# A change to a kernel

A Trainium2 kernel in raw Bass. Each change is traced through the code before it is run; then its result is given, and at the end why.

## The inputs

From the reference program:

~~~python
D_MODEL = 1024
BATCH = 1
SEQ = 256
DEPTH = 1
A_HEADS = 8
A_HEAD_DIM = 64
A_WIDTH = A_HEADS * A_HEAD_DIM
MOBA_BLOCK = 256
MOBA_TOPK = 3
MOBA_Q_CHUNK = 32
REL_BUCKETS = 32
REL_MAX_DIST = 128
B_HEADS = 8
B_HEAD_DIM = 64
B_WIDTH = B_HEADS * B_HEAD_DIM
DECAY_LORA = 64
AAA_LORA = 64
GATE_LORA = 160
GN_EPS = 64e-5
COL_A = 3 * A_WIDTH
COL_B = 3 * B_WIDTH + DECAY_LORA + AAA_LORA + GATE_LORA
COL_G = 2 * D_MODEL
TOTAL_IN = COL_A + COL_B + COL_G
PEER_HEADS = 8
PEER_NKEYS = 128
PEER_EXPERTS = PEER_NKEYS * PEER_NKEYS
PEER_TOPK = 16
PEER_QDIM = 256
PEER_HALF = PEER_QDIM // 2
PEER_CHUNK = 128
RMS_EPS = 1e-6
NEG = -1e30
kernel_name = 'moba_rwkv7_peer_hybrid'
_drawn_inputs = setup_inputs
def setup_inputs(seed: int = 0) -> dict:
    key = jax.random.key(seed)
    ks = jax.random.split(key, 26)
    f32 = jnp.float32
    L = DEPTH
    def nrm(k, shape, scale):
        return jax.random.normal(k, shape, f32) * scale
    ratio = jnp.arange(B_WIDTH, dtype=f32) / (B_WIDTH - 1)
    return {
        'x': nrm(ks[0], (BATCH, SEQ, D_MODEL), 1.0),
        'norm1_g': 1.0 + nrm(ks[1], (L, D_MODEL), 0.02),
        'w_in': nrm(ks[2], (L, D_MODEL, TOTAL_IN), D_MODEL ** -0.5),
        'rwkv_mu': jax.random.uniform(ks[3], (L, COL_B), f32),
        'w0': (-6.5 + 5.0 * ratio ** 0.85)[None, :] + nrm(ks[4], (L, B_WIDTH), 0.1),
        'w_lora_up': nrm(ks[5], (L, DECAY_LORA, B_WIDTH), 0.1),
        'a0': nrm(ks[6], (L, B_WIDTH), 0.1),
        'a_lora_up': nrm(ks[7], (L, AAA_LORA, B_WIDTH), AAA_LORA ** -0.5),
        'g_lora_up': nrm(ks[8], (L, GATE_LORA, B_WIDTH), GATE_LORA ** -0.5),
        'k_k': 0.85 + nrm(ks[9], (L, B_WIDTH), 0.05),
        'k_a': 1.0 + nrm(ks[10], (L, B_WIDTH), 0.05),
        'r_k': nrm(ks[11], (L, B_HEADS, B_HEAD_DIM), 0.1),
        'lnx_g': 1.0 + nrm(ks[12], (L, B_WIDTH), 0.02),
        'lnx_b': nrm(ks[13], (L, B_WIDTH), 0.02),
        'w_proj_a': nrm(ks[14], (L, A_WIDTH, D_MODEL), A_WIDTH ** -0.5),
        'w_proj_b': nrm(ks[15], (L, B_WIDTH, D_MODEL), B_WIDTH ** -0.5),
        'w_out': nrm(ks[16], (L, D_MODEL, D_MODEL), D_MODEL ** -0.5),
        'norm2_g': 1.0 + nrm(ks[17], (L, D_MODEL), 0.02),
        'peer_wq': nrm(ks[18], (L, D_MODEL, PEER_HEADS * PEER_QDIM), D_MODEL ** -0.5),
        'peer_subkeys': nrm(ks[19], (L, PEER_HEADS, 2, PEER_NKEYS, PEER_HALF), PEER_HALF ** -0.5),
        'peer_u': nrm(ks[20], (L, PEER_EXPERTS, D_MODEL), D_MODEL ** -0.5),
        'peer_v': nrm(ks[21], (L, PEER_EXPERTS, D_MODEL), 0.5),
        'rel_bias': nrm(ks[22], (A_HEADS, REL_BUCKETS), 0.5),
        'normf_g': 1.0 + nrm(ks[23], (D_MODEL,), 0.02),
    }
def setup_inputs(seed=0):
    import zlib
    import numpy as np
    out = dict(_drawn_inputs(seed))
    spreads = {}
    factors = {'lnx_g': 2.976, 'lnx_b': 2.873, 'normf_g': 2.902}
    for name, (base, spread) in spreads.items():
        noise = np.random.default_rng([zlib.crc32(name.encode()), seed]).standard_normal(out[name].shape)
        drawn = base * np.exp(spread * noise) if base else spread * noise
        out[name] = jnp.asarray(drawn.astype(out[name].dtype))
    for name, factor in factors.items():
        out[name] = (out[name] * factor).astype(out[name].dtype)
    return out
~~~

## The kernel

This version passes the check below. Parts that the changes do not touch are left out, as marked.

~~~python
import math
from contextlib import ExitStack
import concourse.bass as bass
from concourse import mybir
F32 = mybir.dt.float32
F32R = mybir.dt.float32r
BF16 = mybir.dt.bfloat16
F16 = mybir.dt.float16
U32 = mybir.dt.uint32
ALU = mybir.AluOpType
ACT = mybir.ActivationFunctionType
AX_X = mybir.AxisListType.X
P = 128
T = 256
NT = T // P
D = 1024
KT = D // P
HEADS = 8
HD = 64
W = HEADS * HD
CT = W // P
LORA = 64
GLORA = 160
NMIX = 15
NB_GATE = 16
# ... lines 26 to 33 stand in the diff
RMS_EPS = 1e-6
GN_EPS = 64e-5
NEG = -1e30
LOWEST = -3.0e38
RAW = 4
# ... lines 39 to 42 left out
V_W0, V_A0, V_KK, V_KA, V_RK, V_LG, V_LB = 16, 20, 24, 28, 32, 36, 40
# ... lines 44 to 49 left out
def block_program(nc, x, w_in, w_proj, w_out, w_q, u_t, v_t, vecs, gain_row, lora_wa, lora_g, rel_bias_t, bucket_onehot,
                  consts, subkeys_t, out):
    with ExitStack() as ctx:
        def sb(name, shape, dt=F32):
            return ctx.enter_context(nc.sbuf_tensor(name, shape, dt))
        def sem(name):
            return ctx.enter_context(nc.semaphore(name))
# ... lines 57 to 59 left out
        xh = sb("xh", [P, KT, T], F32R)
        xl = sb("xl", [P, KT, T], F32R)
        raw_at = -(-nc.sbuf_base // 32) * 32
        raw = sb("raw", [P, RAW, D])
        lo = nc.alloc_sbuf_tensor_at("lo", [P, RAW, D], F32R, offset=raw_at)
        hi = sb("hi", [P, RAW, D], F32R)
# ... lines 66 to 79 left out
        small = sb("small", [P, 96])
        rms = small[:, 56:60]
        gn_eps = small[:, 60:61]
        PS = ctx.enter_context(nc.psum_tensor("PS", [P, 8, 512], F32))
        bias_dram = nc.dram_tensor("bias_rows", [HEADS, 512], F32, kind="Internal").ap()
        ident = con[:, C_ID:C_ID + P]
        centred = con[:, C_CEN:C_CEN + P]
        one = con[:, C_M4 + T - 1:C_M4 + T]
        blk = con[:, C_BLK:C_BLK + P]
# ... lines 89 to 92 left out
        def area(a, n, *shape):
            v = arena[:, a:a + n]
            if len(shape) == 2:
                return v.rearrange("p (a b) -> p a b", b=shape[1])
            if len(shape) == 3:
                return v.rearrange("p (a b c) -> p a b c", b=shape[1], c=shape[2])
            return v
# ... lines 100 to 107 left out
        oh = nc.alloc_sbuf_tensor_at("oh", [P, KT, T], F32R, offset=arena_at + 4 * 4096)
        ol = nc.alloc_sbuf_tensor_at("ol", [P, KT, T], F32R, offset=arena_at + 4 * 6144)
        R0 = 8192
# ... lines 111 to 117 stand in the diff
        PT01 = hot[:].rearrange("p a b c d -> p (a b c d)").rearrange("p (h k) -> p h k", h=HEADS)
        mixw, mixg = area(R0 + 21504, 256, 1, T), area(R0 + 21760, 512, 2, T)
        kB, vB, rB = area(R0 + 16384, 1024, CT, T), area(R0 + 17408, 1024, CT, T), area(R0 + 18432, 1024, CT, T)
        mix = [mixw[:, 0, :]] + [kB[:, c, :] for c in range(CT)] + [mixg[:, c, :] for c in range(2)]
        mix += [rB[:, c, :] for c in range(CT)] + [vB[:, c, :] for c in range(CT)]
# ... lines 123 to 126 left out
        lg1 = area(R0 + 23552, 512)
# ... lines 128 to 134 left out
        lw, aB = slot(8), slot(9)
        Lz = area(R0 + 10240, CT * 257, CT, 257)
        E = area(R0 + 11268, CT * 2 * 129, CT, 2, 129)
        EI, kk, k2 = (area(R0 + 12300 + 1024 * n, 1024, CT, T) for n in range(3))
        tmp, rk = area(R0 + 19456, 1024, CT, T), area(R0 + 20480, 1024, CT, T)
        mats = area(R0 + 8192, 8192, 16, 4, P)
        S8 = area(R0 + 16384, 1024, 8, P)
        W8 = area(R0 + 17408, 1024, 8, P)
        WT = area(R0 + 18432, 1024, 8, P)
        VT = [area(R0 + 19456, 1024, 8, P), area(R0 + 20480, 1024, 8, P)]
        P1 = area(R0 + 21504, 1024, 8, P)
        Gs = area(R0 + 22528, 512)
# ... lines 147 to 153 stand in the diff
        S = area(22528, 4096, 2, 16, P)
        tv = area(26624, 512, 2, 256)
        ti = area(27136, 512, 2, 256).bitcast(U32)
# ... lines 157 to 166 left out
        def query_reversed(a):
            return a.rearrange("p (n t) -> p n t", t=P)[:, :, ::-1]
# ... lines 169 to 187 left out
        lo_pool = sem("lo_made_by_gpsimd")
        unit_done = sem("unit_multiplied")
        act_evac = sem("act_evacuated")
        dve_evac = sem("dve_evacuated")
        dve_step = sem("dve_step")
# ... lines 193 to 196 left out
        xt_ps, xt_sb = sem("xt_ps"), sem("xt_sb")
        sq_made, ss_made, rms_ps, scaled = sem("sq_made"), sem("ss_made"), sem("rms_spread"), sem("scaled")
        xh_made, xl_dve, xl_pool = sem("xh_made"), sem("xl_made_by_vector"), sem("xl_made_by_gpsimd")
# ... lines 200 to 210 stand in the diff
        mix_made, lor_act, lor_ps, lor_sb, lor_g = (sem("mix_made"), sem("lora_act"), sem("lora_ps"), sem("lora_sb"),
                                                    sem("lora_g_sb"))
        mid_made, e_made, kk_sq, g_lor_ps = sem("mid_made"), sem("e_made"), sem("kk_sq"), sem("lora_g_ps")
        rkv_made, bon_ps, tok_ps, tok_sb = sem("rkv_made"), sem("bonus_ps"), sem("tok_ps"), sem("tok_sb")
# ... lines 215 to 217 left out
        turned_made = sem("turned_keys_made")
        xt_dve = sem("xt_made_by_vector")
        kept = sem("unchanged_columns_kept")
# ... lines 221 to 227 stand in the diff
                                               sem("square_sums_made"))
        subk_in, score_ps, score_sb = sem("subk_in"), sem("score_ps"), sem("score_sb")
        shift_made, exp_made, picks_made, picks_ps, picks_sb = (sem("shift_made"), sem("exp_made"), sem("picks_made"),
# ... lines 231 to 241 left out
        U_Q = U_OUT + KT
        U_U = U_Q + 2 * HEADS
        U_V = U_U + NKEYS
        def unit_bank(g):
            if g in MIX_AT:
# ... lines 247 to 253 stand in the diff
            def load(src, j):
                sp.dma_start(raw[:, j, :], src).then_inc(landed[j], 16)
            sp.dma_start(con[:, 0:C_M4], consts[:, 0:C_M4]).then_inc(const_in, 16)
            for n in range(NT):
# ... lines 258 to 262 left out
            sp.wait_ge(dve_step, REL_ROW)
            for dst, src in ((bonehot[0:33], bucket_onehot), (relb[0:32, 0:8], rel_bias_t), (lwa, lora_wa),
                             (lg0, lora_g[0:P]), (lg1[0:GLORA - P], lora_g[P:GLORA])):
                sp.dma_start(dst, src).then_inc(lora_in, 16)
            for g in range(RAW, U_PROJ):
                sp.wait_ge(unit_done, g - 3)
# ... lines 269 to 275 left out
                if 0 <= q < 4:
                    h0, qt = 4 * (q // 2), q % 2
                    src = bass.AP(bias_dram.tensor, 512 * h0 + T - P - qt * P, [[1, P], [512, 4], [1, P + P * qt]])
                    sp.dma_start(Sb[:, h0:h0 + 4, P * qt:P * qt + P + P * qt], src).then_inc(bias_in, 16)
            for g in range(U_PROJ, U_OUT):
                sp.wait_ge(unit_done, g - 3)
                load(w_proj[g - U_PROJ], g % 4)
            for g in range(U_OUT, U_Q):
                sp.wait_ge(unit_done, g - 3)
                load(w_out[g - U_OUT], g % 4)
            for g in range(U_Q, U_U):
                sp.wait_ge(unit_done, g - 3)
# ... lines 288 to 291 left out
            with sp.Fori(0, 32) as i:
                for j in range(RAW):
                    sp.wait_ge(unit_done, 4 * i + (U_U + j - 3))
# ... lines 295 to 310 left out
        def _(pe):
            mm = nc.tensor.matmul
# ... lines 313 to 315 left out
            def splits_ready(g, lo_sem, lo_count):
                pe.wait_ge(hi_made, g + 1)
                pe.wait_ge(lo_sem, lo_count)
# ... lines 319 to 333 left out
            def low_part_made(n):
                def wait(k):
                    if k < XL_POOL:
                        pe.wait_ge(xl_pool, XL_POOL * n + k + 1)
                    else:
                        pe.wait_ge(xl_dve, (KT - XL_POOL) * n + k - XL_POOL + 1)
                return wait
            pe.sem_inc(act_evac, 2)
# ... lines 342 to 344 left out
            for b in range(4):
                for c in range(4):
                    k, n = 2 * b + c // 2, c % 2
                    last = nc.tensor.transpose(PS[:, 4 + b, P * c:P * c + P], xin[:, n, P * k:P * k + P], ident)
                last.then_inc(xt_ps, 1)
# ... lines 350 to 356 stand in the diff
                    pe.wait_ge(act_evac, copied(before[-1]))
                product(PS[:, unit_bank(g), 0:T], g % 4, xh, xl, tile_ready=tile_ready).then_inc(unit_done, 1)
            def units(*gs):
                for g in gs:
                    in_unit(g)
            in_unit(0, low_part_made(0))
            pe.wait_ge(lora_in, 80)
            pe.wait_ge(dve_step, REL_ROW)
            mm(PS[0:8, 3, :], relb[0:33, 0:8], bonehot[0:33, :], start=True, stop=True).then_inc(rows_ps, 1)
            units(1, 2, 3, 4)
            pe.wait_ge(lor_act, 1)
            pe.wait_ge(rows_sb, 1)
            for c in range(CT):
                col, o = slice(P * c, P * c + P), slice(T * (c % 2), T * (c % 2) + T)
                b = 3 + 2 * (c // 2)
                mm(PS[:, b, o], lwa[0:LORA, col], mixw[0:LORA, 0, :], start=True, stop=True)
                last = mm(PS[:, b + 1, o], lwa[LORA:P, col], mixw[LORA:P, 0, :], start=True, stop=True)
# ... lines 374 to 410 stand in the diff
            for k in range(0, 16, 2):
                if k >= 4:
                    pe.wait_ge(mat_sb, k - 2)
                for half, src in ((0, kh), (T, bh)):
                    for m in (MAT_ORDER[k], MAT_ORDER[k + 1]):
                        n, b, c = chunk_head(m)
                        t = slice(P * n, P * n + P)
                        mm(PS[:, 4 + (k + b // HD) % 4, half:half + T], src[b:b + HD, c, t],
# ... lines 419 to 436 stand in the diff
            units(30)
            pe.wait_ge(sc_sb, HEADS)
            pe.wait_ge(act_evac, copied(30))
# ... lines 440 to 464 left out
            def p_turned(*heads):
                pe.wait_ge(vA_sb, 2)
# ... lines 467 to 508 left out
            for h in range(8):
                for n in range(NT):
                    m = 8 * n + h
                    _, b, c = chunk_head(m)
                    hs = slice(P * c + b, P * c + b + HD)
                    o = PS[b:b + HD, 6 + c // 2, T * (c % 2) + P * n:T * (c % 2) + P * n + P]
                    mm(o, vtok[:, n, hs], columns(mats[:, m, 1, :], m), start=True, stop=False)
                    last = mm(o, nSK[:, n, HD * h:HD * h + HD], columns(mats[:, m, 3, :], m), start=False, stop=(n == 0))
                    if n:
# ... lines 518 to 535 stand in the diff
            pe.wait_ge(oa_made, 2)
            for g in range(U_PROJ, U_OUT):
                k = g - U_PROJ
                splits_ready(g, lo_pool, g + 1 - LO_FIRST)
                if k >= 4:
                    pe.wait_ge(y_made, k - 3)
                product(PS[:, PROJ_BANKS[k % 4], 0:T], g % 4, oh, ol, 0, 4)
                if k == 0:
                    pe.wait_ge(ob_made, 2)
                product(PS[:, PROJ_BANKS[k % 4], T:2 * T], g % 4, oh, ol, 4, 8).then_inc(unit_done, 1)
            for g in range(U_OUT, U_Q):
                k = g - U_OUT
                splits_ready(g, lo_pool, g + 1 - LO_FIRST)
                if k >= 4:
                    pe.wait_ge(ql_made, k - 3)
                    pe.wait_ge(sq_made, k - 3)
                    pe.wait_ge(h_kept, k - 3)
                product(PS[:, OUT_BANKS[k % 4], 0:T], g % 4, xh, xl,
                        tile_ready=(lambda k: pe.wait_ge(y_made, k + 1)) if k == 0 else None).then_inc(unit_done, 1)
            def query_unit(i, j, tile_ready=None):
                splits_ready(4 * i + (U_Q + j), lo_dve, 4 * i + (U_Q + j + 1 + LO_DVE_Q))
                pe.wait_ge(act_evac, 4 * i + (ACT_IN + j + 1))
                product(PS[:, j % 2, 0:T], (U_Q + j) % 4, oh, ol, tile_ready=tile_ready).then_inc(unit_done, 1)
# ... lines 559 to 574 left out
            pe.wait_ge(act_evac, evacs + 2)
# ... lines 576 to 584 left out
            def expert_unit(i, j, tile_ready=None):
                splits_ready(4 * i + (U_U + j), lo_pool, 4 * i + (LO_POOL_IN + j + 1))
                product(PS[:, U_BANKS[j], 0:T], (U_U + j) % 4, xh, xl, tile_ready=tile_ready).then_inc(unit_done, 1)
# ... lines 588 to 633 left out
            with pe.Fori(0, NKEYS // 4) as i:
                for j in range(4):
# ... lines 636 to 646 left out
                    last.then_inc(unit_done, 1)
# ... lines 648 to 651 left out
        def _(act):
            def make_hi(G, j):
                act.wait_ge(landed[j], 16 * G + 16)
                nc.scalar.copy(hi[:, j, :], raw[:, j, :]).then_inc(hi_made, 1)
            def hi_ahead(base, i, j):
                make_hi(i + (base + j + 2) // 4, (base + j + 2) % 4)
            def rms_root(n):
                act.wait_ge(inv_made, n + 1)
                nc.scalar.activation(rms[:, 0:2], rms[:, 0:2], ACT.Sqrt).then_inc(root_made, 1)
            def operand_high(n, k0=0, k1=KT):
                for k in range(k0, k1):
                    act.wait_ge(scaled, KT * n + k + 1)
                    nc.scalar.copy(xh[:, k, :], xn[:, k, :]).then_inc(xh_made, 1)
# ... lines 665 to 673 left out
            def finished(g):
                hi_ahead(g, 0, 0)
                act.wait_ge(unit_done, g + 1)
                return PS[:, unit_bank(g), 0:T]
            def mix_evac(*gs):
                for i in gs:
                    nc.scalar.activation(mix[i], finished(MIX_AT[i]), ACT.Copy, scale=vec[:, V_KEEP + i:V_KEEP + i + 1]
# ... lines 681 to 692 stand in the diff
            def gate_copy(*gs):
                for g in gs:
                    nc.scalar.copy(gate(GATE_AT.index(g)), finished(g)).then_inc(act_evac, 1)
            act.wait_ge(keep_made, 1)
            mix_evac(0)
            act.wait_ge(rows_ps, 1)
            nc.scalar.copy(rowsb[0:HEADS, :], PS[0:HEADS, 3, :]).then_inc(rows_sb, 1)
            mix_evac(1)
            act.wait_ge(mix_made, 1)
            nc.scalar.activation(mixw[0:LORA, 0, :], mixw[0:LORA, 0, :], ACT.Tanh).then_inc(lor_act, 1)
            mix_evac(2, 3, 4)
            for c2 in range(2):
                act.wait_ge(lor_ps, c2 + 1)
                for dst, v0, b in ((lw, V_W0, 3), (aB, V_A0, 4)):
                    for c in (2 * c2, 2 * c2 + 1):
                        nc.scalar.activation(dst[:, c, :], PS[:, b + 2 * c2, T * (c % 2):T * (c % 2) + T], ACT.Sigmoid,
                                             bias=vec[:, v0 + c:v0 + c + 1]).then_inc(lor_sb, 1)
# ... lines 710 to 720 stand in the diff
                nc.scalar.copy(gB[:, 2 * b:2 * b + 2, :].rearrange("p a b -> p (a b)"), PS[:, 4 + b, :]).then_inc(lor_g, 1)
# ... lines 722 to 748 stand in the diff
                a, b = (0, P) if n == 0 else (P, P + T)
                nc.scalar.activation(Sb[:, h, a:b], Sb[:, h, a:b], ACT.Exp, bias=small[:, 8 * n + h:8 * n + h + 1],
                                     accum_out=small[:, 16 + 8 * n + h:17 + 8 * n + h]).then_inc(sc_exp, 1)
            for n in range(4 * len(LEVELS)):
                act.wait_ge(flip_ps, n + 1)
                q = n % 4
                nc.scalar.copy(W8[:, 2 * q:2 * q + 2, :].rearrange("p a b -> p (a b)"), PS[:, q, 0:T]).then_inc(flip_sb, 1)
                if 4 <= n < 20:
                    exponential((n - 4) % HEADS, (n - 4) // HEADS)
            def normalise(*heads):
                act.wait_ge(sum_inv, 1)
                for h in heads:
                    for n, a, b in ((0, 0, P), (1, P, P + T)):
                        nc.scalar.activation(Sb[:, h, a:b], Sb[:, h, a:b], ACT.Copy,
                                             scale=small[:, 16 + 8 * n + h:17 + 8 * n + h]).then_inc(p_made, 1)
            def p_columns(*heads):
                for h in heads:
                    act.wait_ge(pt_ps, h + 1)
                    nc.scalar.copy(PT01[:, h, :], PS[:, 6 + h % 2, 0:T]).then_inc(pt_sb, 1)
                    nc.scalar.copy(PT2[:, h, :], PS[:, 6 + h % 2, T:T + P]).then_inc(pt_sb, 1)
# ... lines 769 to 779 left out
            gate_evac(34)
            p_columns(6, 7)
            gate_evac(35)
# ... lines 783 to 795 stand in the diff
                nc.scalar.activation(rstd[:, 2 * b:2 * b + 2, :].rearrange("p a b -> p (a b)"), PS[:, 4 + b, :], ACT.Sqrt,
# ... lines 797 to 803 stand in the diff
            output_high(1)
            gate_copy(40, 41, 42)
            act.wait_ge(act_evac, copied(42))
            nc.scalar.activation(late_gates, late_gates, ACT.Sigmoid).then_inc(gates_bulk, 1)
            for g in range(U_PROJ, U_OUT):
# ... lines 809 to 811 left out
                nc.scalar.copy(xh[:, k, :], PS[:, PROJ_BANKS[k % 4], 0:T]).then_inc(yh_made, 1)
            for g in range(U_OUT, U_Q):
# ... lines 814 to 817 left out
                nc.scalar.activation(oh[:, k, :], h, ACT.Copy, scale=vec[:, V_N2 + k:V_N2 + k + 1]).then_inc(qh_made, 1)
                nc.scalar.copy(xT[:, k, :], h).then_inc(h_kept, 1)
            def query_evac(i, j):
                hi_ahead(U_Q, i, j)
                act.wait_ge(unit_done, 4 * i + (U_Q + j + 1))
                nc.scalar.copy(qT[:, 4 * i + j, :], PS[:, j % 2, 0:T]).then_inc(act_evac, 1)
# ... lines 824 to 835 left out
            act.wait_ge(xl_pool, 2 * XL_POOL)
            act.wait_ge(xl_dve, 2 * (KT - XL_POOL))
            for m in range(8):
                act.wait_ge(score_ps, m + 1)
                nc.scalar.activation(S[:, m // 4, 4 * (m % 4):4 * (m % 4) + 4, :].rearrange("p a b -> p (a b)"),
                                     PS[:, 4 + m % 4, :], ACT.Copy, scale=rms[:, m // 4:m // 4 + 1]).then_inc(score_sb, 1)
# ... lines 842 to 855 left out
            def low_one_hots(i, j):
                n = 4 * i + j
                act.wait_ge(hot_made, n + 1)
                for k in range(4):
                    last = nc.scalar.activation(oh1_low[:, j % 2, k, :], oh1[:, j % 2, k, :], ACT.Copy,
                                                scale=gt[:, bass.ds(16 * i + (4 * j + k), 1)])
# ... lines 862 to 901 left out
        def _(pool):
# ... lines 903 to 907 left out
            def operand_low(n):
                for k in range(XL_POOL):
                    pool.wait_ge(xh_made, KT * n + k + 1)
                    nc.gpsimd.tensor_tensor(xl[:, k, :], xn[:, k, :], xh[:, k, :].bitcast(F32),
                                            ALU.subtract).then_inc(xl_pool, 1)
# ... lines 913 to 930 left out
        def _(dve):
            steps = [0]
            def link(ins):
                steps[0] += 1
                ins.then_inc(dve_step, 1)
                dve.wait_ge(dve_step, steps[0])
# ... lines 937 to 942 left out
            def per_channel(a):
                return vec[:, a:a + 1]
            def rms_inverse(dst, src, inv):
                link(V.tensor_scalar(dst, src, 1.0 / D, RMS_EPS, ALU.mult, ALU.add))
                V.reciprocal(dst, dst).then_inc(inv, 1)
            def rms_scale(n, gain, bank, k0=0, k1=KT):
                dve.wait_ge(rms_ps, n + 1)
                for k in range(k0, k1):
                    V.scalar_tensor_tensor(out=xn[:, k, :], in0=xT[:, k, :], scalar=per_channel(gain + k),
                                           in1=PS[:, bank, 0:T], op0=ALU.mult, op1=ALU.mult).then_inc(scaled, 1)
            def operand_low(n):
# ... lines 954 to 961 stand in the diff
                              ).then_inc(xt_sb, 1)
            dve.wait_ge(ss_made, NT)
            rms_inverse(rms[:, 0:2], rms[:, 0:2], inv_made)
# ... lines 965 to 969 left out
            V.memset(gn_eps, GN_EPS).then_inc(eps_made, 1)
# ... lines 971 to 974 left out
            def mix_in(*gs):
                for g in gs:
                    dve.wait_ge(mix_half, g + 1)
                    V.scalar_tensor_tensor(out=mix[g][:, 1:T], in0=PS[:, unit_bank(MIX_AT[g]), 0:T - 1], scalar=per_channel(V_MU + g),
                                           in1=mix[g][:, 1:T], op0=ALU.mult, op1=ALU.add).then_inc(mix_made, 1)
# ... lines 980 to 982 left out
            V.memset(Lz[:, :, 0:1], 0.0)
            mix_in(1, 2, 3, 4)
            dve.wait_ge(mix_made, 5)
            for c in range(CT):
# ... lines 987 to 992 stand in the diff
                    dve.wait_ge(lor_sb, 4 * (c // 2) + c % 2 + 1)
                    last = V.tensor_tensor_scan(Lz[:, c, 1:T + 1], E[:, 0, 0:2, :].rearrange("p a b -> p (a b)")[:, 0:T],
                                                lw[:, c, :], 0.0, ALU.mult, ALU.add)
                return last
            decay = math.exp(-0.5)
            scan(0, 1)
            mix_in(7)
            link(scan(2, 3))
            mids = Lz[:, :, HD:HD + P + 1:P]
            V.tensor_scalar(small[:, 32:40].rearrange("p (c n) -> p c n", n=2), mids, decay, None, ALU.mult)
# ... lines 1003 to 1037 stand in the diff
            dve.wait_ge(rows_out, 16)
            dve.wait_ge(bon_ps, 1)
            dve.wait_ge(mix_made, NMIX)
# ... lines 1041 to 1045 left out
            dve.wait_ge(rkv_made, 2)
# ... lines 1047 to 1068 left out
            V.tensor_copy(turned[HD:P], KR[HD:P, :, 0, P:T][..., ::-1]).then_inc(turned_made, 1)
# ... lines 1070 to 1075 left out
            V.tensor_reduce(small[:, 0:8], Sb[:, :, 0:P], AX_X, ALU.max, negate=True).then_inc(sc_max, 1)
            V.tensor_reduce(small[:, 8:16], Sb[:, :, P:P + T], AX_X, ALU.max, negate=True).then_inc(sc_max, 1)
# ... lines 1078 to 1093 left out
            V.reciprocal(small[:, 16:32], small[:, 16:32]).then_inc(sum_inv, 1)
            for n in range(NT):
# ... lines 1096 to 1103 left out
                if n == 0:
                    dve.wait_ge(st_ps, 1)
                    for h in range(2):
                        rows = slice(HD * h, HD * h + HD)
                        V.tensor_tensor(ST[rows, h], PS[rows, 5, 0:CT * HD].rearrange("p (c i) -> p c i", i=HD),
                                        small[rows, 48:52].unsqueeze(2).to_broadcast([HD, CT, HD]),
                                        ALU.mult).then_inc(st_sb, 1)
            for c in range(CT):
# ... lines 1112 to 1128 stand in the diff
            for b in range(2):
                dve.wait_ge(gn_root, b + 1)
                last = V.reciprocal(rstd[:, 2 * b:2 * b + 2, :], rstd[:, 2 * b:2 * b + 2, :])
            link(last)
# ... lines 1133 to 1135 left out
            for b in range(2):
                V.tensor_tensor(half_bank(b), half_bank(b), bonus[:, 2 * b:2 * b + 2, :], ALU.add).then_inc(on_made, 1)
            for b in range(2):
                dve.wait_ge(oh_made, b + 1)
                V.tensor_tensor(ol[:, 4 + 2 * b:6 + 2 * b, :], half_bank(b), oh[:, 4 + 2 * b:6 + 2 * b, :].bitcast(F32),
                                ALU.subtract).then_inc(ob_made, 1)
# ... lines 1142 to 1145 left out
            dve.wait_ge(act_evac, 2 + ACT_IN)
            dve.wait_ge(gates_bulk, 2)
            for k in range(KT):
                pa, pb = PS[:, PROJ_BANKS[k % 4], 0:T], PS[:, PROJ_BANKS[k % 4], T:2 * T]
                dve.wait_ge(unit_done, U_PROJ + k + 1)
# ... lines 1151 to 1157 left out
            def query_low(k):
                dve.wait_ge(qh_made, k + 1)
                dve.wait_ge(h_kept, k + 1)
                V.scalar_tensor_tensor(out=ol[:, k, :], in0=PS[:, OUT_BANKS[k % 4], 0:T], scalar=per_channel(V_N2 + k),
                                       in1=oh[:, k, :].bitcast(F32), op0=ALU.mult, op1=ALU.subtract).then_inc(ql_made, 1)
# ... lines 1163 to 1166 left out
            for k in range(KT):
                h = PS[:, OUT_BANKS[k % 4], 0:T]
                dve.wait_ge(unit_done, U_OUT + k + 1)
# ... lines 1170 to 1270 left out
            def coefficients(i, j):
# ... lines 1272 to 1277 left out
                dve.wait_ge(act_evac, n + (2 + ACT_IN + 16 + HALF + 1))
# ... lines 1279 to 1284 left out
            dve.wait_ge(act_evac, 2 + ACT_IN + 16 + HALF)
# ... lines 1286 to 1307 left out
            for b in range(4):
                if b % 2 == 0:
                    dve.wait_ge(fin_root, b // 2 + 1)
                h = slice(512 * (b % 2), 512 * (b % 2) + 512)
# ... lines 1312 to 1322 stand in the diff
    return m // 8, HD * (m % 8 // 4), m % 4
def shape_constants(np):
    r = np.arange(P)
# ... lines 1326 to 1353 left out
def kernel(**inputs):
# ... lines 1355 to 1359 left out
    def units(w):
        n = w.shape[1] // P
        return _np.ascontiguousarray(w.reshape(KT, P, n, P).transpose(2, 1, 0, 3)).reshape(n, P, D)
# ... lines 1363 to 1369 left out
    w_all = _np.concatenate([w[:, lora], w[:, o + W:o + 2 * W], w[:, lora.stop:n_in], spare, w[:, o:o + W],
                             w[:, o + 2 * W:o + 3 * W], w[:, 0:o], w[:, n_in + 3 * P:]], axis=1)
    early = [w[:, n_in + P * k:n_in + P * k + P] for k in range(3)]
    w_all = _np.concatenate([w_all[:, 0:10 * P], early[0], w_all[:, 10 * P:11 * P], early[1], w_all[:, 11 * P:12 * P],
                             early[2], w_all[:, 12 * P:]], axis=1)
    m = i['rwkv_mu'][0]
    mu = _np.concatenate([m[3 * W:3 * W + 2 * LORA], m[W:2 * W], m[3 * W + 2 * LORA:], spare[0], m[0:W], m[2 * W:3 * W]])
    vecs = _np.concatenate([cols(a) for a in (
# ... lines 1378 to 1386 stand in the diff
        'u_units': i['peer_u'][0].reshape(NKEYS, NKEYS, KT, P).transpose(1, 3, 2, 0).reshape(NKEYS, P, D),
        'v_units': i['peer_v'][0].reshape(NKEYS, NKEYS, D).transpose(1, 0, 2),
        'vecs': vecs,
        'gain_row': i['normf_g'].reshape(1, D),
# ... lines 1391 to 1407 left out
~~~

## The check

Each version is built for the chip and then run in the instruction-level simulator with its race detector on. The run must end, and the outputs must be finite and agree with the reference within bounds. A version can fail by a data race, a semaphore race, a deadlock, NaN or inf, wrong values, a read of memory that it has not written, or a refusal by the build. The simulator fills memory that was never written with NaN and refuses most reads of bytes that still belong to an earlier tile. The race detector takes semaphore waits and drains, with what follows from them, as order. Queue order serves between TensorE's matmuls and transposes, except in the row-tile case below; on another engine it does not order a compute instruction's write after an earlier compute instruction's read, whatever the distance. It also counts as data races, when nothing orders them, two engines on one PSUM bank and 32-partition quadrant, reads included; two matmuls from different row tiles of one tiling mode into one bank and quadrant; and two Pool instructions in which different Q7 cores both read or both write the same 16 partitions, the cores being counted from each operand's start partition. A wait on an engine's compute instruction covers its earlier compute instructions. Most reads of SBUF or PSUM bytes last written under another tensor's name are refused, padding included.

## Change 1, to the kernel above

~~~diff
--- before.py
+++ after.py
@@ -26,8 +26,8 @@
 MIX_AT = [0, 1, 2, 3, 4, 5, 6, 7, 8, 9, 11, 13, 15, 16, 17]
 GATE_AT = [10, 12, 14] + list(range(30, 43))
 U_QKV = 18
-ACT_IN = 3 * CT + NB_GATE
-U_PROJ = NMIX + ACT_IN
+ACT_IN = 2 * CT + NB_GATE
+U_PROJ = NMIX + ACT_IN + CT
 LO_FIRST = 4
 NKEYS = 128
 TOPK = 16
@@ -111,7 +111,7 @@
         xin = area(R0 + 8192, 2048, NT, D)
         sq = area(R0 + 10240, 2048, KT, T)
         xn = area(R0 + 15360, 2048, KT, T)
-        qA, kA, vA = area(3072, 1024, CT, T), area(4096, 1024, CT, T), area(6144, 1024, CT, T)
+        qA, kA = area(3072, 1024, CT, T), area(4096, 1024, CT, T)
         Sb = area(0, 3072, HEADS, 384)
         vtokA = area(5120, 1024, NT, W)
         PT2 = area(7168, 1024, HEADS, P)
@@ -147,7 +147,8 @@
         nSK = area(R0 + 23040, 1024, 2, 512)
         ST = area(R0 + 24064, 512, 2, CT, HD)
         turned = area(R0 + 4096, 512, CT, P)
-        osb, rstd, osq = (area(R0 + 16384 + 1024 * n, 1024, CT, T) for n in range(3))
+        rstd, osq = area(R0 + 17408, 1024, CT, T), area(R0 + 18432, 1024, CT, T)
+        blk_rk = area(R0 + 15872, 512, CT, P)
         coef = area(0, P * T, P, T)
         qT = area(16384, 4096, 16, T)
         subk = area(20480, 2048, 16, P)
@@ -200,11 +201,11 @@
         inv_made, root_made = sem("inverse_made"), sem("root_made")
         kk_root, gn_root, kk_ps = sem("kk_root"), sem("gn_root"), sem("kk_sums")
         keep_made, mix_half, gates_bulk = sem("keep_made"), sem("mix_half"), sem("gates_bulk")
-        eps_made, osb_act, osq_made, on_made, oh_made = (sem("eps_made"), sem("o_sb_by_scalar"), sem("o_squared"),
+        eps_made, osq_made, on_made, oh_made = (sem("eps_made"), sem("o_squared"),
                                                          sem("o_normed"), sem("o_high_made"))
         lora_in = sem("lora_in")
         rows_ps, rows_sb, rows_out, bias_in = sem("rows_ps"), sem("rows_sb"), sem("rows_out"), sem("bias_in")
-        vA_ps, vA_sb = sem("vA_ps"), sem("vA_sb")
+        vA_sb = sem("vA_sb")
         sc_ps, sc_sb, sc_max, sc_exp, p_made = sem("sc_ps"), sem("sc_sb"), sem("sc_max"), sem("sc_exp"), sem("p_made")
         sum_inv = sem("sum_inverse")
         pt_ps, pt_sb, oa_ps, oa_made = sem("pt_ps"), sem("pt_sb"), sem("oa_ps"), sem("oa_made")
@@ -221,7 +222,7 @@
         p1_ps, p1_sb, x_ps, x_sb = sem("p1_ps"), sem("p1_sb"), sem("x_ps"), sem("x_sb")
         g_ps, g_sb, sk_ps, sk_sb, st_ps, st_sb = (sem("g_ps"), sem("g_sb"), sem("sk_ps"), sem("sk_sb"), sem("st_ps"),
                                                   sem("st_sb"))
-        o_ps, o_sb, cen_ps, var_ps, ob_made = sem("o_ps"), sem("o_sb"), sem("cen_ps"), sem("var_ps"), sem("ob_made")
+        o_ps, var_ps, ob_made, blk_made = sem("o_ps"), sem("var_ps"), sem("ob_made"), sem("scaled_blocks_made")
         y_made, h_made = sem("y_made"), sem("h_made")
         ysum_made, yh_made = sem("gated_sum_made"), sem("y_high_made")
         qh_made, ql_made, h_kept, sums_made = (sem("query_high_made"), sem("query_low_made"), sem("h_kept"),
@@ -247,7 +248,7 @@
                 return MIX_AT.index(g) % 3
             return g % 2 if g >= U_QKV else 6
         def copied(g):
-            return 2 + g + 1 - len([u for u in MIX_AT if u <= g])
+            return 2 + g + 1 - len([u for u in MIX_AT + list(range(26, 30)) if u <= g])
         block = ctx.enter_context(nc.Block())
         @block.sync
         def _(sp):
@@ -350,7 +351,7 @@
             spread_rms(0, 2)
             def in_unit(g, tile_ready=None):
                 splits_ready(g, *((lo_dve, g + 1) if g < LO_FIRST else (lo_pool, g + 1 - LO_FIRST)))
-                before = [p for p in range(g) if unit_bank(p) == unit_bank(g)]
+                before = [p for p in range(g) if unit_bank(p) == unit_bank(g) and p not in range(26, 30)]
                 if before and before[-1] in MIX_AT:
                     pe.wait_ge(mix_made, MIX_AT.index(before[-1]) + 1)
                 elif before:
@@ -374,37 +375,38 @@
                 if c % 2:
                     last.then_inc(lor_ps, 1)
             units(5, 6)
-            def head_sums(banks, stationary, src, done):
+            def head_sums(banks, src, done):
                 for c in range(CT):
-                    last = mm(PS[:, banks[c // 2], T * (c % 2):T * (c % 2) + T], stationary, src[:, c, :], start=True,
+                    last = mm(PS[:, banks[c // 2], T * (c % 2):T * (c % 2) + T], blk, src[:, c, :], start=True,
                               stop=True)
                     if c % 2:
                         last.then_inc(done, 1)
             pe.wait_ge(kk_sq, 1)
             pe.wait_ge(lor_sb, 4)
-            head_sums((7, 3), blk, tmp, kk_ps)
+            head_sums(KK_BANKS, tmp, kk_ps)
             units(7, 8)
             pe.wait_ge(lor_act, 3)
             pe.wait_ge(lor_sb, 2 * CT)
             for c in range(CT):
                 col, o = slice(P * c, P * c + P), slice(T * (c % 2), T * (c % 2) + T)
                 mm(PS[:, 4 + c // 2, o], lg0[:, col], mixg[:, 0, :], start=True, stop=False)
-                last = mm(PS[:, 4 + c // 2, o], lg1[0:32, col], mixg[0:32, 1, :], start=False, stop=True)
+                last = mm(PS[:, 4 + c // 2, o], lg1[:, col], mixg[:, 1, :], start=False, stop=True)
                 if c % 2:
                     last.then_inc(g_lor_ps, 1)
             units(*range(9, U_QKV + CT))
             pe.wait_ge(rkv_made, 1)
             pe.wait_ge(lor_g, 2)
+            pe.wait_ge(blk_made, 1)
             for c in range(CT):
-                last = mm(PS[:, 4 + c // 2, T * (c % 2):T * (c % 2) + T], blk, rk[:, c, :], start=True, stop=True)
+                last = mm(PS[:, 4 + c // 2, T * (c % 2):T * (c % 2) + T], blk_rk[:, c, :], rk[:, c, :], start=True, stop=True)
             last.then_inc(bon_ps, 1)
             pe.wait_ge(rkv_made, 2)
-            pe.wait_ge(kk_root, 2)
             pe.wait_ge(mix_made, NMIX)
             pe.wait_ge(act_evac, copied(GATE_AT[2]))
             for bank, src, n in ((6, vB, 0), (7, vB, 1), (2, kh, 0), (3, bh, 0)):
                 for c in range(CT):
-                    last = nc.tensor.transpose(PS[:, bank, P * c:P * c + P], src[:, c, P * n:P * n + P], ident)
+                    o, tokens = PS[:, bank, P * c:P * c + P], src[:, c, P * n:P * n + P]
+                    last = mm(o, tokens, centred, start=True, stop=True) if bank > 3 else nc.tensor.transpose(o, tokens, ident)
                 last.then_inc(tok_ps, 1)
             pe.wait_ge(tok_sb, 4)
             pe.wait_ge(bon_made, 1)
@@ -419,18 +421,25 @@
                            columns(KR[b:b + HD, c, :, t], m), start=True, stop=True).then_inc(mat_ps, 1)
                 if k % 4 == 2:
                     units(U_QKV + CT + k // 4)
-            units(26, 27, 28, 29)
+            for g in range(26, 30):
+                splits_ready(g, lo_pool, g + 1 - LO_FIRST)
+                for k in (2 * (g - 26), 2 * (g - 26) + 1):
+                    c = slice(W * (k % 2), W * (k % 2) + W)
+                    for n in range(NT):
+                        o, t = PS[:, 2 + n, :], slice(P * n, P * n + P)
+                        mm(o, xh[:, k, t], hi[:, g % 4, c], start=(k == 0), stop=False)
+                        mm(o, xl[:, k, t], hi[:, g % 4, c], start=False, stop=False)
+                        last = mm(o, xh[:, k, t], lo[:, g % 4, c], start=False, stop=(k == KT - 1))
+                last.then_inc(unit_done, 1)
             pe.wait_ge(mat_sb, 16)
-            pe.wait_ge(act_evac, copied(29))
-            for n in range(NT):
-                for c in range(CT):
-                    last = nc.tensor.transpose(PS[:, 4 + n, P * c:P * c + P], vA[:, c, P * n:P * n + P], ident)
-                last.then_inc(vA_ps, 1)
+            pe.wait_ge(act_evac, copied(25))
             for h in range(HEADS):
                 b, c = HD * (h % 2), h // 2
                 bank = S_BANKS[h % 4]
                 if h >= 4:
                     pe.wait_ge(sc_sb, h - 3)
+                elif h == 2:
+                    pe.wait_ge(vA_sb, 2)
                 mm(PS[:, bank, 0:P], qA[b:b + HD, c, 0:P], kA[b:b + HD, c, 0:P], start=True, stop=True)
                 mm(PS[:, bank, P:P + T], qA[b:b + HD, c, P:T], kA[b:b + HD, c, :], start=True,
                    stop=True).then_inc(sc_ps, 1)
@@ -518,18 +527,15 @@
                         last = mm(o, ST[:, b // HD, c, :], KR[:, c, 1, P:T], start=False, stop=True)
             last.then_inc(o_ps, 1)
             units(36)
-            pe.wait_ge(o_sb, 1)
-            pe.wait_ge(osb_act, 1)
-            head_sums((2, 3), centred, osb, cen_ps)
             for h in range(HEADS):
                 b, c = HD * (h % 2), h // 2
-                o = PS[b:b + HD, 6 + c // 2, T * (c % 2):T * (c % 2) + T]
+                o = PS[b:b + HD, 2 + c // 2, T * (c % 2):T * (c % 2) + T]
                 mm(o, vtokA[:, 0, HD * h:HD * h + HD], PT01[:, h, :], start=True, stop=False)
                 last = mm(o[:, P:T], vtokA[:, 1, HD * h:HD * h + HD], PT2[:, h, :], start=False, stop=True)
                 if h % 4 == 3:
                     last.then_inc(oa_ps, 1)
             pe.wait_ge(osq_made, 2)
-            head_sums((4, 5), blk, osq, var_ps)
+            head_sums((4, 5), osq, var_ps)
             units(*range(37, U_PROJ))
             evacs = ACT_IN
             pe.wait_ge(act_evac, 2 + evacs)
@@ -681,12 +687,12 @@
                                          ).then_inc(mix_half, 1)
             def evac(*gs):
                 for g in gs:
-                    kind, c = (g - U_QKV) // CT, (g - U_QKV) % CT
-                    if kind == 0:
+                    c = (g - U_QKV) % CT
+                    if g < U_QKV + CT:
                         nc.scalar.copy(query_reversed(qA[:, c, :]), finished(g).rearrange("p (n t) -> p n t", t=P)
                                        ).then_inc(act_evac, 1)
                     else:
-                        nc.scalar.copy((kA, vA)[kind - 1][:, c, :], finished(g)).then_inc(act_evac, 1)
+                        nc.scalar.copy(kA[:, c, :], finished(g)).then_inc(act_evac, 1)
             def gate_evac(*gs):
                 for g in gs:
                     nc.scalar.activation(gate(GATE_AT.index(g)), finished(g), ACT.Sigmoid).then_inc(act_evac, 1)
@@ -710,11 +716,10 @@
             mix_evac(5, 6)
             act.wait_ge(mix_made, 7)
             nc.scalar.activation(mixg[:, 0, :], mixg[:, 0, :], ACT.Sigmoid).then_inc(lor_act, 1)
-            nc.scalar.activation(mixg[0:32, 1, :], mixg[0:32, 1, :], ACT.Sigmoid).then_inc(lor_act, 1)
+            nc.scalar.activation(mixg[:, 1, :], mixg[:, 1, :], ACT.Sigmoid).then_inc(lor_act, 1)
             for b in range(2):
                 act.wait_ge(kk_ps, b + 1)
-                nc.scalar.activation(tmp[:, 2 * b:2 * b + 2, :].rearrange("p a b -> p (a b)"), PS[:, (7, 3)[b], :],
-                                     ACT.Sqrt).then_inc(kk_root, 1)
+                nc.scalar.activation(PS[:, KK_BANKS[b], :], PS[:, KK_BANKS[b], :], ACT.Sqrt).then_inc(kk_root, 1)
             mix_evac(7, 8)
             for b in range(2):
                 act.wait_ge(g_lor_ps, b + 1)
@@ -722,27 +727,34 @@
             mix_evac(9)
             gate_copy(10)
             decay = math.exp(-0.5)
-            for c in range(CT):
+            def factors(*cs):
                 act.wait_ge(mid_made, 1)
-                for n in range(NT):
-                    m = 32 + 2 * c + n
-                    nc.scalar.activation(E[:, c, n, :], Lz[:, c, P * n:P * n + P + 1], ACT.Exp,
-                                         bias=small[:, m:m + 1], scale=-decay).then_inc(e_made, 1)
-                    nc.scalar.activation(EI[:, c, P * n:P * n + P], Lz[:, c, P * n + 1:P * n + P + 1], ACT.Exp,
-                                         bias=small[:, m + 8:m + 9], scale=decay).then_inc(e_made, 1)
-                mix_evac(10 + c)
-                if c < 2:
-                    gate_copy(12 + 2 * c)
+                for c in cs:
+                    for n in range(NT):
+                        m = 32 + 2 * c + n
+                        nc.scalar.activation(E[:, c, n, :], Lz[:, c, P * n:P * n + P + 1], ACT.Exp,
+                                             bias=small[:, m:m + 1], scale=-decay).then_inc(e_made, 1)
+                        nc.scalar.activation(EI[:, c, P * n:P * n + P], Lz[:, c, P * n + 1:P * n + P + 1], ACT.Exp,
+                                             bias=small[:, m + 8:m + 9], scale=decay).then_inc(e_made, 1)
+            factors(0, 1)
+            mix_evac(10)
+            gate_copy(12)
+            factors(2, 3)
+            mix_evac(11)
+            gate_copy(14)
+            mix_evac(12, 13)
             nc.scalar.activation(small[:, 48:52], small[:, 52:56], ACT.Exp, scale=decay).then_inc(e_made, 1)
             mix_evac(14)
             evac(18, 19, 20, 21)
             for n, dst in enumerate((vtok[:, 0, :], vtok[:, 1, :], tokk, tokb)):
                 act.wait_ge(tok_ps, n + 1)
                 nc.scalar.copy(dst, PS[:, (6, 7, 2, 3)[n], :]).then_inc(tok_sb, 1)
-            evac(*range(22, 30))
+            evac(*range(22, 26))
+            for g in range(26, 30):
+                hi_ahead(g, 0, 0)
+            act.wait_ge(unit_done, 30)
             for n in range(NT):
-                act.wait_ge(vA_ps, n + 1)
-                nc.scalar.copy(vtokA[:, n, :], PS[:, 4 + n, :]).then_inc(vA_sb, 1)
+                nc.scalar.copy(vtokA[:, n, :], PS[:, 2 + n, :]).then_inc(vA_sb, 1)
             gate_copy(30)
             def exponential(h, n):
                 act.wait_ge(sc_max, n + 1)
@@ -783,13 +795,11 @@
             act.wait_ge(act_evac, copied(30))
             nc.scalar.activation(early_gates[:], early_gates[:], ACT.Sigmoid).then_inc(gates_bulk, 1)
             act.wait_ge(o_ps, 1)
-            nc.scalar.copy(osb[:, 2:4, :].rearrange("p a b -> p (a b)"), PS[:, 7, :]).then_inc(osb_act, 1)
+            for b in range(2):
+                nc.scalar.activation(osq[:, 2 * b:2 * b + 2, :].rearrange("p a b -> p (a b)"), PS[:, 6 + b, :],
+                                     ACT.Square).then_inc(osq_made, 1)
             gate_evac(36)
             nc.scalar.preload_act_table(ACT.Sqrt)
-            for b in range(2):
-                act.wait_ge(cen_ps, b + 1)
-                nc.scalar.activation(osq[:, 2 * b:2 * b + 2, :].rearrange("p a b -> p (a b)"), PS[:, 2 + b, :],
-                                     ACT.Square).then_inc(osq_made, 1)
             act.wait_ge(eps_made, 1)
             for b in range(2):
                 act.wait_ge(var_ps, b + 1)
@@ -797,7 +807,7 @@
                                      scale=1.0 / HD, bias=gn_eps).then_inc(gn_root, 1)
             def output_high(b):
                 act.wait_ge(on_made, b + 1)
-                nc.scalar.copy(oh[:, 4 + 2 * b:6 + 2 * b, :].rearrange("p a b -> p (a b)"), PS[:, 2 + b, :]
+                nc.scalar.copy(oh[:, 4 + 2 * b:6 + 2 * b, :].rearrange("p a b -> p (a b)"), PS[:, 6 + b, :]
                                ).then_inc(oh_made, 1)
             gate_copy(37, 38, 39)
             output_high(0)
@@ -954,8 +964,9 @@
                 for k in range(XL_POOL, KT):
                     dve.wait_ge(xh_made, KT * n + k + 1)
                     V.tensor_tensor(xl[:, k, :], xn[:, k, :], xh[:, k, :].bitcast(F32), ALU.subtract).then_inc(xl_dve, 1)
+            V.memset(lg1, 0.0).then_inc(dve_step, 1)
             V.memset(relb[0:64, :], NEG).then_inc(dve_step, 1)
-            steps[0] += 1
+            steps[0] += 2
             for b in range(4):
                 dve.wait_ge(xt_ps, b + 1)
                 V.tensor_copy(xT[:, 2 * b:2 * b + 2, :], PS[:, 4 + b, :].rearrange("p (a b) -> p a b", a=2)
@@ -987,6 +998,10 @@
                 last = V.tensor_scalar(kk[:, c, :], kB[:, c, :], per_channel(V_KK + c), None, ALU.mult)
             link(last)
             V.tensor_tensor(tmp, kk, kk, ALU.mult).then_inc(kk_sq, 1)
+            dve.wait_ge(xl_pool, XL_POOL)
+            for c in range(CT):
+                last = V.tensor_scalar(blk_rk[:, c, :], blk, per_channel(V_RK + c), None, ALU.mult)
+            last.then_inc(blk_made, 1)
             mix_in(5, 6)
             def scan(*cs):
                 for c in cs:
@@ -1003,35 +1018,40 @@
             V.tensor_scalar(small[:, 40:48].rearrange("p (c n) -> p c n", n=2), mids, -decay, None, ALU.mult)
             V.tensor_tensor(small[:, 52:56].unsqueeze(2), mids[:, :, 0:1], mids[:, :, 1:2], ALU.subtract
                             ).then_inc(mid_made, 1)
-            mix_in(8)
             dve.wait_ge(lor_sb, 2 * CT)
             for c in range(CT):
                 last = V.tensor_scalar(k2[:, c, :], aB[:, c, :], 1.0, per_channel(V_KA + c), ALU.subtract, ALU.mult)
             link(last)
+            mix_in(8)
+            roots = [PS[:, b, :] for b in KK_BANKS]
+            for b in range(2):
+                dve.wait_ge(kk_root, b + 1)
+                last = V.tensor_scalar(roots[b], roots[b], 1e-12, None, ALU.max)
+            link(last)
+            link(V.reciprocal(roots[0], roots[0]))
             mix_in(9)
+            link(V.reciprocal(roots[1], roots[1]))
+            for b in range(2):
+                last = V.tensor_tensor(kk[:, 2 * b:2 * b + 2, :], roots[b].rearrange("p (a b) -> p a b", a=2),
+                                       kk[:, 2 * b:2 * b + 2, :], ALU.mult)
+            link(last)
             link(V.scalar_tensor_tensor(out=k2, in0=k2, scalar=1.0, in1=kB, op0=ALU.add, op1=ALU.mult))
-            dve.wait_ge(kk_root, 2)
-            link(V.tensor_scalar(tmp, tmp, 1e-12, None, ALU.max))
             mix_in(10)
-            link(V.reciprocal(tmp, tmp))
-            link(V.tensor_tensor(kk, kk, tmp, ALU.mult))
+            dve.wait_ge(mix_made, 11)
+            V.tensor_tensor(rk, rB, k2, ALU.mult).then_inc(rkv_made, 1)
+            link(V.tensor_tensor(aB, kk, aB, ALU.mult))
             mix_in(11)
-            V.tensor_tensor(aB, kk, aB, ALU.mult)
-            dve.wait_ge(mix_made, 11)
-            for c in range(CT):
-                last = V.scalar_tensor_tensor(out=rk[:, c, :], in0=rB[:, c, :], scalar=per_channel(V_RK + c),
-                                              in1=k2[:, c, :], op0=ALU.mult, op1=ALU.mult)
-            last.then_inc(rkv_made, 1)
-            dve.wait_ge(rkv_made, 1)
-            mix_in(12)
             dve.wait_ge(e_made, 4 * CT)
             V.tensor_tensor(bh[0:HD], aB[0:HD], EI[0:HD], ALU.mult)
             V.tensor_tensor(turn(bh[HD:P]), turn(aB[HD:P])[..., ::-1], turn(EI[HD:P])[..., ::-1], ALU.mult)
-            mix_in(13)
+            mix_in(12)
             V.tensor_tensor(kh, k2, EI, ALU.mult)
             for n in range(NT):
                 t = slice(P * n, P * n + P)
                 V.tensor_tensor(KR[:, :, 0, t], kk[:, :, t], E[:, :, n, 0:P], ALU.mult)
+            mix_in(13)
+            for n in range(NT):
+                t = slice(P * n, P * n + P)
                 last = V.tensor_tensor(KR[:, :, 1, t], rB[:, :, t], E[:, :, n, 1:P + 1], ALU.mult)
             last.then_inc(rkv_made, 1)
             mix_in(14)
@@ -1112,17 +1132,15 @@
                 last = V.tensor_scalar(gB[:, c, :], gB[:, c, :], per_channel(V_LG + c), None, ALU.mult)
             link(last)
             dve.wait_ge(x_sb, 8 * len(LEVELS))
-            dve.wait_ge(o_ps, 1)
-            V.tensor_copy(osb[:, 0:2, :], PS[:, 6, :].rearrange("p (a b) -> p a b", a=2)).then_inc(o_sb, 1)
             def half_bank(b):
-                return PS[:, 2 + b, :].rearrange("p (a b) -> p a b", a=2)
+                return PS[:, 6 + b, :].rearrange("p (a b) -> p a b", a=2)
             for b in range(2):
                 dve.wait_ge(osq_made, b + 1)
                 last = V.tensor_tensor(half_bank(b), half_bank(b), gB[:, 2 * b:2 * b + 2, :], ALU.mult)
             link(last)
             for b in range(2):
                 dve.wait_ge(oa_ps, b + 1)
-                o = query_reversed(PS[:, 6 + b, :])
+                o = query_reversed(PS[:, 2 + b, :])
                 heads = [t[:, 2 * b:2 * b + 2, :].rearrange("p a (n t) -> p (a n) t", t=P) for t in (oh, ol)]
                 link(V.tensor_copy(heads[0], o))
                 V.tensor_tensor(heads[1], o, heads[0].bitcast(F32), ALU.subtract).then_inc(oa_made, 1)
@@ -1312,11 +1330,12 @@
                 V.scalar_tensor_tensor(out=result[:, b // 2, h], in0=PS[:, b, :], scalar=rms[:, b // 2 * 2:b // 2 * 2 + 1],
                                        in1=gain_all[:, h], op0=ALU.mult, op1=ALU.mult).then_inc(fin_sb, 1)
 XL_POOL = 5
+KK_BANKS = [7, 3]
 S_BANKS = [6, 7, 2, 3]
 U_BANKS = [0, 1, 4, 5]
 PROJ_BANKS = [6, 7, 0, 1]
 OUT_BANKS = [2, 3, 4, 5]
-REL_ROW = 1
+REL_ROW = 2
 BIAS_OUT, BIAS_IN = 5, 8
 MAT_ORDER = [8 * n + 4 * h + c for n in range(2) for c in range(4) for h in range(2)]
 def chunk_head(m):
@@ -1378,9 +1397,11 @@
         i['norm1_g'][0], i['norm2_g'][0], i['w0'][0], i['a0'][0], i['k_k'][0], i['k_a'][0],
         i['r_k'][0].reshape(-1), i['lnx_g'][0], i['lnx_b'][0], mu)], axis=1)
     consts, hot = shape_constants(_np)
+    w_units = units(w_all)
+    w_units[26:30] = w[:, 2 * W:3 * W].reshape(CT, 2, P, W).transpose(0, 2, 1, 3).reshape(CT, P, D)
     arrays = {
         'x': i['x'][0],
-        'w_in_units': units(w_all),
+        'w_in_units': w_units,
         'w_proj_units': units(_np.concatenate([i['w_proj_a'][0], i['w_proj_b'][0]], axis=0)),
         'w_out_units': units(i['w_out'][0]),
         'w_q_units': units(i['peer_wq'][0]),
~~~

### Trace

**Step 1. Hunks in order.**
- Constants: `ACT_IN = 2*CT + NB_GATE` = 24; `U_PROJ` = 15+24+4 = 43, the old value.
- Areas: `vA` dropped; `osb` dropped; `rstd` and `osq` keep their places; new `blk_rk` at R0+15872, 512 floats.
- Semaphores: `osb_act`, `vA_ps`, `o_sb`, `cen_ps` dropped; `blk_made` added.
- `copied` and `in_unit` skip units 26 to 29.
- PE: `head_sums` always uses `blk`; kk sums in `KK_BANKS` [7, 3]; `lg1` and `mixg[:, 1]` at full height; bonus through `blk_rk`; `kk_root` wait removed; `vB` turned by a matmul with `centred`; units 26 to 29 accumulate V by tokens in banks 2 and 3; score head 2 waits `vA_sb`; attention output moves from banks 6/7 to 2/3; centring sums removed.
- ACT: Sqrt in PSUM, `factors` regrouped, `vtokA` from banks 2/3, Square from banks 6/7, `output_high` from banks 6/7.
- DVE: `lg1` memset, `blk_rk`, PSUM reciprocals, reordered `mix_in`, `half_bank` now 6+b, attention read from 2+b.
- Tail: `REL_ROW` 2; host rows for units 26 to 29.

**Step 2. Counts.** Do `copied` and `ACT_IN` match the increments? Evacuations by unit 25: gates 10, 12, 14 and units 18 to 25, so 11, plus 2 seeded = 13. `copied(25)` = 2+26-15 = 13. `copied(30)` = 2+31-15-4 = 14, and gate 30 is the twelfth evacuation. At the end 8+16 = 24 plus 2 gives 26 = `2 + ACT_IN`. They agree. Unit 30 (bank 0) takes unit 24 as predecessor and 31 takes 25.

**Step 3. `lg1` memset.** It comes first and increments `dve_step`; the `relb` memset is the second, with `steps[0] += 2`. The sync queue waits `REL_ROW` = 2 before its DMA writes `lg1[0:32]`, and PE waits `lora_in` 80 and `REL_ROW`. Rows 32 to 127 are zero weights times sigmoid values of the spare columns, so they add nothing.

**Step 4. `blk_rk`.** Its 15872..16384 covers `xn[2]` and `xn[3]` (15360+512 to 15360+1024). Pool reads both, since `XL_POOL = 5`. `dve.wait_ge(xl_pool, XL_POOL)` covers Pool's reads, and Pool waited `xh_made`, which covers ACT's. `k2` ends at 15372, `kB` begins at 16384. `mats` overlays it later, and its evacuations follow `mat_ps`, issued on PE after the bonus. Row p of `blk` is scaled by `r_k` of channel p, the same sum as before. PE waits `blk_made`. The `blk` load is visible to DVE through PE's constant wait, which is in left-out lines.

**Step 5. kk roots in PSUM.** PE fills bank 7, then bank 3; bank 3's earlier contents are read by `lor_sb` 4. ACT waits `kk_ps` b+1, DVE waits `kk_root` b+1. Every dependent DVE pair is linked: max, both reciprocals, the `kk` product. One input of each DVE operation is in PSUM, which the Trainium skill's PSUM page allows for VectorE. Meanwhile units use banks 0 to 2 and 6, the gate LoRA 4 and 5. Does losing the `kk_root` wait free banks 7 and 3 too soon? `rkv_made` 2 comes after the `kk` product on DVE, so it closes that.

**Step 6. Order of mixes.** ACT: sqrt, mix 7, 8, 9, gate 10, factors(0,1), mix 10, gate 12, factors(2,3), mix 11, gate 14, mix 12, 13, 14. DVE: `mid_made`, 8, 9, 10, 11, `e_made` 16, 12, 13, 14. Unit 16 needs `mix_made` 11, unit 17 needs 12; both are given before DVE meets `mix_half` 14 and 15. No cycle. `rk` waits `mix_made` 11 and a linked `k2`; `aB` is linked before `bh`.

**Step 7. Centred tokens.** `mm(o, tokens, centred)` gives tokens transposed times `centred`, a centring along each head's value channels. Output and state are linear in v and that map acts on the value index only, so o emerges centred; the bonus still uses `vB`. The variance of o is then the mean of squares.

**Step 8. Units 26 to 29.** Host row for unit u, parity s, partition p is 256u+128s+p, matching `k = 2*(g-26)+s`. Trip g=26: k=0 has `start=True` in banks 2 and 3, k=1 accumulates; g=29 ends with k=7 and `stop`. Each product is [128, 512], one bank. Banks 2 and 3 were read out by `tok_sb` 4. ACT makes highs 28 to 31 without waiting on 26 to 29; load 31 needs `unit_done` 28. ACT then waits 30 and copies. Scores enter banks 2 and 3 at h=2 after `vA_sb` 2.

**Step 9. Group norm.** ACT squares banks 6/7 after `o_ps`; DVE scales each bank after `osq_made`. PE writes attention into 2/3 and variance into 4/5; the earlier readers of those banks lie partly in left-out lines, so nothing is claimed there. DVE reads 2+b after `oa_ps`, then gives `oa_made`.

**Step 10. Who frees banks 6 and 7?** `half_bank` is now 6 and 7, while `PROJ_BANKS = [6, 7, 0, 1]` is unchanged. First trip of the projection, g=43, k=0: waits `act_evac` 26, `oa_made` 2, `hi_made` 44, `lo_pool` 40; then `product(PS[:, PROJ_BANKS[k % 4], 0:T], g % 4, oh, ol, 0, 4)` writes bank 6. Only afterwards comes `pe.wait_ge(ob_made, 2)`.

DVE's last use of bank 6 is the subtraction `V.tensor_tensor(ol[:, 4 + 2 * b:6 + 2 * b, :], half_bank(b), ...)` at b=0, which gives `ob_made` 1. `oa_made` 2 is much earlier on DVE, ahead even of `gn_root`. Formerly that wait did free bank 6, since it held the attention output.

**Step 11. Could `act_evac` 26 cover it?** ACT runs `output_high(0)`, `output_high(1)`, then gate copies 40 to 42. So 26 implies `on_made` 2, covering the bonus additions on both banks and ACT's reads. The b=0 subtraction comes after `on_made` 2 on DVE and waits `oh_made` 1; ACT never waits for its result before gate 42. `hi_made` 44 comes from ACT at unit 41's `finished`. `lo_pool` counts low parts of weights; Pool's loop is partly left out, but its purpose needs only raw and high. No printed edge places the read before the write. They meet in the same bank, quadrants and bytes, columns 0:256. The Trainium skill's PSUM page calls a TensorE write beside a VectorE read of one bank and quadrant a collision, with no arbitration.

**Step 12. Weighing.** Steps 2 to 8 close on printed lines, and step 9 leaves only left-out bank readers. Step 10 leaves PE's first projection product unordered with DVE's low-part read of bank 6, whichever happens sooner in time. A detector that counts only waits and drains as order should report it. The forecast is a data race on PSUM bank 6.

Verdict before the run: it fails with a data race (chance of passing: 6 in 100).

### Result

The version failed with a data race.

~~~text
PsumBankConflict: PSUM bank conflict (core 0): PE WRITE(PS) and the earlier DVE READ(PS) both use PSUM bank 6, partitions 0-31, and nothing orders them: the earlier instruction is DVE instruction #214 and engine PE is only synchronized with DVE instructions through #213.
Prior Instruction I-5377 : DVE TensorTensor wait:S[o_high_made]>=1 out=[dt.float32r@ol_56_set+1024:[[2048, 128], [1, 512]]] in=[dt.float32@PS_set+3072:[[4096, 128], [1, 512]], dt.float32@oh_55_set+1024:[[2048, 128], [1, 512]]] op=AluOpType.subtract  update:S[ob_made]++1
Current Instruction I-1984 :  PE Matmult wait:S[lo_made_by_gpsimd]>=40 out=[dt.float32@PS_set+3072:[[4096, 128], [1, 256]]] in=[dt.float32r@oh_55_set:[[2048, 128], [1, 256]], dt.float32r@hi_set+3072:[[4096, 128], [1, 128]]] start_tensor_calc=True stop_tensor_calc=False tile_size=(128, 128) tile_position=(0, 0) 
~~~

## Trying a fix

Step 10 found this fault. PE I-1984 is its first projection product into bank 6; DVE #214, I-5377, is its b=0 subtraction, whose `ob_made` increment PE had not awaited. The repair needs `ob_made` 1 before that product; `ob_made` 2 already precedes bank 7's.

~~~diff
--- before.py
+++ after.py
@@ -541,4 +541,5 @@
             pe.wait_ge(act_evac, 2 + evacs)
             pe.wait_ge(oa_made, 2)
+            pe.wait_ge(ob_made, 1)
             for g in range(U_PROJ, U_OUT):
                 k = g - U_PROJ
~~~

The wait puts DVE's last read of bank 6 before PE's write; ACT's read is covered through `oh_made`. No count or space changes. The subtraction depends on `gn_root`, `var_ps` and `oh_made`, all issued without the projection, so no cycle appears. Bank 7 and the output banks 2 to 5 have their waits. The remaining risk is a fault in left-out later lines, or wrong values, which the stopped run never compared; both look small. Chance of passing: 88 in 100.

The patched version passed the check.

The run confirms that `ob_made` 1 before the first product supplies the missing order, and no later fault appeared; the patched version was not run on a chip. The wait cures the fault without surplus order: 1 is the count of the b=0 subtraction. It gives up the overlap of the first product's attention half with DVE's b=0 subtraction; the b=1 subtraction, on bank 7, may still run beside that half. A `PROJ_BANKS` order starting with banks 0 and 1 might keep that overlap; no run tested it.

## Why change 1 failed

The deciding rule is in the check's text and the Trainium skill's PSUM page: two engines on one bank and quadrant need order. Before the change bank 6 held attention output, whose last reader gives `oa_made`; the group-norm result was in banks 2 and 3.

That page says the chip does not arbitrate: overlap raises `PSUM_COLLISION` and corrupts reads. By the code, a write that came first would replace columns 0:256 before DVE reads them (not run).

The trace in hindsight. Step 10 decided it, and step 11 rightly ruled out `act_evac` 26 as cover, since ACT never waits for the subtraction's result.

Step 12 is false in "Steps 2 to 8 close on printed lines": step 4 itself left the order of the `blk` load before DVE's read to "left-out lines".

Step 9's unseen readers of the attention and variance banks, step 4's constant wait, step 7's bonus through `vB` and step 11's guess at what Pool's loop needs rested on left-out lines. The message settles the last: PE knew DVE only through #213 after the `lo_pool` wait. The pass of the patched version settles the others for the checker.

To carry over. When a change moves data to another PSUM bank, find each engine's last access, read or write, to each bank and quadrant under the new assignment. Check that waits or drains order it before the next engine's first access there; a wait that covered the old assignment's last reader need not cover the new one.
